# A change to a kernel

A Trainium2 kernel in raw Bass. Each change is traced through the code before it is run; then its result is given, and at the end why.

## The inputs

From the reference program:

~~~python
D_MODEL = 1024
BATCH = 1
SEQ = 512
DEPTH = 1
D_MIX = D_MODEL
D_ATT = D_MIX // 2
D_HYENA = D_MIX - D_ATT
DIFF_HEAD_DIM = 64
V_HEAD_DIM = 2 * DIFF_HEAD_DIM
N_DIFF_HEADS = D_ATT // V_HEAD_DIM
N_HYENA_GROUPS = 8
HYENA_GROUP_DIM = D_HYENA // N_HYENA_GROUPS
D_IN = 3 * D_ATT + 3 * D_HYENA
HYENA_SHORT_CONV = 3
HYENA_EMB_DIM = 33
HYENA_FILTER_ORDER = 64
HYENA_DECAY_TARGET = 1e-2
HYENA_FAST_DECAY = 0.3
HYENA_SLOW_DECAY = 1.5
D_FF = 2816
REL_BUCKETS = 32
REL_MAX_DIST = 128
Q_BLOCK = 128
RMS_EPS = 1e-6
kernel_name = "hymba_diffattn_hyena_macaron_encoder"
F32 = jnp.float32
_drawn_inputs = setup_inputs
def setup_inputs(seed: int = 0) -> dict:
    key = jax.random.key(seed)
    ks = iter(jax.random.split(key, 48))
    def nrm(shape, scale):
        return jax.random.normal(next(ks), shape, F32) * scale
    def gain(shape):
        return 1.0 + nrm(shape, 0.02)
    D, L, FO, E = D_MODEL, DEPTH, HYENA_FILTER_ORDER, HYENA_EMB_DIM
    return {
        "x": nrm((BATCH, SEQ, D), 1.0),
        "rel_bias": nrm((REL_BUCKETS, N_DIFF_HEADS), 0.2),
        "ffn1_norm": gain((L, D)),
        "ffn1_w_gate": nrm((L, D, D_FF), D ** -0.5),
        "ffn1_w_up": nrm((L, D, D_FF), D ** -0.5),
        "ffn1_w_down": nrm((L, D_FF, D), D_FF ** -0.5),
        "mix_norm": gain((L, D)),
        "w_in": nrm((L, D, D_IN), D ** -0.5),
        "lambda_q1": nrm((L, DIFF_HEAD_DIM), 0.1),
        "lambda_k1": nrm((L, DIFF_HEAD_DIM), 0.1),
        "lambda_q2": nrm((L, DIFF_HEAD_DIM), 0.1),
        "lambda_k2": nrm((L, DIFF_HEAD_DIM), 0.1),
        "diff_subln": gain((L, V_HEAD_DIM)),
        "hy_conv_w": nrm((L, HYENA_SHORT_CONV, 3 * D_HYENA), HYENA_SHORT_CONV ** -0.5),
        "hy_conv_b": nrm((L, 3 * D_HYENA), 0.02),
        "hy_f_w1": nrm((L, E, FO), E ** -0.5),
        "hy_f_b1": nrm((L, FO), 0.02),
        "hy_f_w2": nrm((L, FO, FO), FO ** -0.5),
        "hy_f_b2": nrm((L, FO), 0.02),
        "hy_f_w3": nrm((L, FO, FO), FO ** -0.5),
        "hy_f_b3": nrm((L, FO), 0.02),
        "hy_f_w4": nrm((L, FO, 2 * D_HYENA), FO ** -0.5),
        "hy_f_freq": gain((L, FO)),
        "hy_bias": nrm((L, D_HYENA), 1.0),
        "hy_out_norm": gain((L, D_HYENA)),
        "w_out": nrm((L, D_MIX, D), D_MIX ** -0.5),
        "ffn2_norm": gain((L, D)),
        "ffn2_w_gate": nrm((L, D, D_FF), D ** -0.5),
        "ffn2_w_up": nrm((L, D, D_FF), D ** -0.5),
        "ffn2_w_down": nrm((L, D_FF, D), D_FF ** -0.5),
        "final_norm": gain((D,)),
    }
def setup_inputs(seed=0):
    import zlib
    import numpy as np
    out = dict(_drawn_inputs(seed))
    spreads = {}
    factors = {'ffn1_norm': 4.617,
     'lambda_k1': 8.0,
     'lambda_q2': 8.0,
     'diff_subln': 7.276,
     'hy_conv_b': 2.856,
     'hy_f_b1': 3.487,
     'hy_f_b2': 3.319,
     'hy_f_b3': 2.706,
     'hy_f_freq': 5.004,
     'hy_out_norm': 5.692,
     'ffn2_norm': 8.0,
     'final_norm': 2.777}
    for name, (base, spread) in spreads.items():
        noise = np.random.default_rng([zlib.crc32(name.encode()), seed]).standard_normal(out[name].shape)
        drawn = base * np.exp(spread * noise) if base else spread * noise
        out[name] = __import__('jax').numpy.asarray(drawn.astype(out[name].dtype))
    for name, factor in factors.items():
        out[name] = (out[name] * factor).astype(out[name].dtype)
    return out
~~~

## The kernel

This version passes the check below. Parts that the changes do not touch are left out, as marked.

~~~python
from contextlib import ExitStack
import math
import numpy as np
import concourse.bass as bass
from concourse import mybir
F32 = mybir.dt.float32
F32R = mybir.dt.float32r
ALU = mybir.AluOpType
ACT = mybir.ActivationFunctionType
AX = mybir.AxisListType
P = 128
D = 1024
S = 512
FF = 2816
KD = D // P
NF = FF // P
NT = S // P
HEADS = 4
DK = 64
NG = 4
# ... lines 21 to 34 left out
N_MIX = N_DOWN1 + 3 * KD
N_OUT = N_MIX + 6 * HEADS
N_FF2 = N_OUT + KD
N_DOWN2 = N_FF2 + 2 * NF
N_END = N_DOWN2 + 3 * KD
assert all(n % RAW == 0 for n in (N_DOWN1, N_MIX, N_OUT, N_FF2, N_DOWN2, N_END))
X_BANKS = (4, 5, 6, 1, 3, 7, 4, 5)
KEPT_BY_ACT = 2
WARM = 10
# ... lines 44 to 58 stand in the diff
for _name, _n in (("ffn1_norm", KD), ("mix_norm", KD), ("ffn2_norm", KD), ("final_norm", KD),
                  ("conv_w", 36), ("conv_b", 12), ("hy_out_norm", NG),
                  ("subln", 1)):
# ... lines 62 to 67 left out
def build(nc, a, out):
    ctx = ExitStack()
    with ctx:
# ... lines 71 to 89 left out
        ident, _ = place("ident", [P, P])
# ... lines 91 to 93 left out
        eps, _ = place("eps", [P, 1])
# ... lines 95 to 98 left out
        mix_r, _ = place("mix_r", [P, 48])
# ... lines 100 to 123 left out
        bias, bias_at = place("bias", [P, 2, bias_w])
        q_t, q_t_at = place("q_t", [P, S])
        k_t, k_t_at = place("k_t", [P, S])
        v_t, _ = place("v_t", [P, S])
        v_nat, _ = place("v_nat", [P, NT, P])
# ... lines 129 to 156 left out
        squares_h, _ = place("squares_h", [P, NG, S], at=hdiff_at)
# ... lines 158 to 174 left out
        bank = [ctx.enter_context(nc.psum_tensor(f"bank{i}", [P, S], F32)) for i in range(8)]
# ... lines 176 to 190 left out
        x_turned, resid_set, resid_sq, ssq_added, x_hi_made, x_split = (
            sem(n) for n in ("x_turned", "resid_set", "resid_sq", "ssq_added", "x_hi_made", "x_split"))
# ... lines 193 to 202 left out
        proj_read, score_sum, logit_set, prob_set, attn_set, r0_set = (
            sem(n) for n in ("proj_read", "score_sum", "logit_set", "prob_set", "attn_set", "r0_set"))
        v_turned, v_set, attn_turned, attn_t_set, pv_sum, att_sq, att_o_set = (
            sem(n) for n in ("v_turned", "v_set", "attn_turned", "attn_t_set", "pv_sum", "att_sq", "att_o_set"))
# ... lines 207 to 210 left out
        ends_zero, long_odd, long_sum, long_half, long_read, hy_o_set = (
            sem(n) for n in ("ends_zero", "long_odd", "long_sum", "long_half", "long_read", "hy_o_set"))
        hy_sq, hy_col_sum, hy_root, hy_inv, hy_wide, hy_spread, hy_scaled, mh_hi_made, mh_split = (
            sem(n) for n in ("hy_sq", "hy_col_sum", "hy_root", "hy_inv", "hy_wide", "hy_spread", "hy_scaled",
                             "mh_hi_made", "mh_split"))
        att_col_sum, att_mean, att_root, att_inv, att_spread, att_scaled, ma_hi_made, ma_split, out_sum = (
            sem(n) for n in ("att_col_sum", "att_mean", "att_root", "att_inv", "att_spread", "att_scaled",
# ... lines 218 to 220 left out
        dve_chain = sem("dve_chain")
        def wait(eng, s, count):
            if not (isinstance(count, int) and count <= 0):
                eng.wait_ge(s, count)
        def number(n0, stride=0, i=0):
# ... lines 226 to 230 left out
        GAIN = ["ffn1_norm", "mix_norm", "ffn2_norm", "final_norm"]
# ... lines 232 to 235 left out
        def _(sp):
            def load(src, kb, n0, stride=0, i=0):
                slot = n0 % RAW
                wait(sp, w_split, number(n0 - RAW + 1, stride, i))
                dst = raw[:, slot, 0:kb, :]
                if src.shape[1] != kb:
                    dst = dst.rearrange("p (k j) c -> p k (j c)", j=2)
                sp.dma_start(dst, src).then_inc(raw_landed[slot], 16)
            def others():
                sp.dma_start(z_t[:], a["c_z"]).then_inc(mlp_landed, 16)
                with nc.allow_non_contiguous_dma(reason="columns of constants"):
                    for k, name in enumerate(("hy_f_b1", "hy_f_b2", "hy_f_b3", "hy_f_freq")):
                        sp.dma_start(mlp_c[:, k:k + 1], a[name].rearrange("o f -> f o")).then_inc(mlp_landed, 16)
                    for name, key in (("mix_norm", "mix_norm"), ("ffn2_norm", "ffn2_norm"),
                                      ("conv_b", "hy_conv_b"), ("hy_out_norm", "hy_out_norm"),
                                      ("subln", "diff_subln")):
                        src = a[key].rearrange("o (k p) -> p (o k)", p=P)
                        sp.dma_start(cols[:, COLS[name]:COLS[name] + src.shape[1]], src).then_inc(cols_landed, 16)
# ... lines 254 to 268 left out
            def mlp_weights():
                sp.wait_ge(lam_dot, 2)
                for dst, name in ((w1, "hy_f_w1"), (w2, "hy_f_w2"), (w3, "hy_f_w3")):
                    sp.dma_start(dst[:], a[name][0]).then_inc(mlp_landed, 16)
# ... lines 273 to 314 left out
            for n, (part, pair) in enumerate(OUT_TILES):
                load(w[:, 4 * part:4 * part + 4, 2 * pair * P:2 * (pair + 1) * P], KD, N_OUT + n)
                if n == 1:
                    sp.wait_ge(resid_saved, 16)
                    sp.wait_ge(long_sum, NG)
# ... lines 320 to 330 left out
        def _(pool):
            nc.gpsimd.memset(ones[:], 1.0).then_inc(consts_set, 1)
            nc.gpsimd.memset(eps[:], EPS).then_inc(consts_set, 1)
# ... lines 334 to 338 left out
            def squares(s):
                wait(pool, ssq_summed, s - 1)
# ... lines 341 to 352 left out
            pool.wait_ge(w_used, N_MIX)
            nc.gpsimd.memset(zpad[:], 0.0).then_inc(pads_set, 1)
            for h in range(HEADS):
                wait(pool, logit_set, 2 * NT * (h - 1))
                toeplitz = bass.AP(vec_dram.tensor, vec_dram.offset + h * 2 * S, [[1, P], [1, bias_w]])
                pool.dma_start(bias[:, h % 2, :], toeplitz).then_inc(bias_landed[h % 2], 16)
# ... lines 359 to 361 left out
        def _(act):
            act.dma_start(ident[:], a["c_ident"]).then_inc(ident_landed, 16)
            act.dma_start(gain_rows[:], a["ffn1_norm"].rearrange("o (k p) -> (o k) p", p=P)).then_inc(gain_landed, 16)
            def split(kb, n0, stride=0, i=0):
                slot, half = n0 % RAW, n0 % SPLIT
                act.wait_ge(raw_landed[slot], number(16 * (n0 // RAW + 1), 16 * stride // RAW, i))
                wait(act, w_used, number(n0 - SPLIT + 1, stride, i))
                nc.scalar.copy(w_hi[:, half, 0:kb, :], raw[:, slot, 0:kb, :]).then_inc(w_hi_made, 1)
            def resid_block(s, j, stride=0, i=0):
                at = number(j, stride, i)
                act.wait_ge(resid_set, number(KD * (s - 1) + j + 1, stride, i))
                act.wait_ge(ssq_added, number((KD + 1) * (s - 1) + j + 1, stride, i))
                nc.scalar.activation(sq[:, j % 2, :], resid[:, at, :], ACT.Square).then_inc(resid_sq, 1)
                if s < 3:
                    nc.scalar.activation(x_hi[:, at, :], resid[:, at, :], ACT.Copy,
                                         scale=cols[:, bass.ds(at + COLS[GAIN[s]], 1)]).then_inc(x_hi_made, 1)
            def root(s):
                act.wait_ge(ssq_summed, s)
                nc.scalar.activation(x_r[:, 4:8], bank[7][:, 0:NT], ACT.Sqrt, bias=eps[:], scale=1.0 / D).then_inc(root_made, 1)
# ... lines 381 to 383 left out
            def gate_up(ffn, n_first, i, first=False):
                for b in range(2):
# ... lines 386 to 401 left out
                    wait(act, h_made, number(f0 - 1, 2, i))
# ... lines 403 to 406 left out
                    nc.scalar.copy(h_hi[:, number(b, 2, i), :], bank[2 + b][:]).then_inc(h_hi_made, 1)
# ... lines 408 to 415 left out
            def x_high(j):
                act.wait_ge(x_turned, j + 1)
                nc.scalar.activation(x_hi[:, j, :], bank[X_BANKS[j]][:], ACT.Copy,
                                     scale=col("ffn1_norm", j)).then_inc(x_hi_made, 1)
            def x_keep(j):
                act.wait_ge(x_split, j + 1)
                nc.scalar.copy(resid[:, j, :], bank[X_BANKS[j]][:]).then_inc(x_kept_act, 1)
            def x_squares(t0, t1):
                for t in range(t0, t1):
                    wait(act, x_sq, t)
                    nc.scalar.activation(sq[:].rearrange("p b s -> p (b s)"), x_nat[:, t, :], ACT.Square,
                                         accum_out=x_r[:, t:t + 1]).then_inc(x_sq, 1)
            def x_roots():
                act.wait_ge(x_sq, NT)
                nc.scalar.activation(x_r[:, 4:8], x_r[:, 0:4], ACT.Sqrt, bias=eps[:], scale=1.0 / D).then_inc(x_root, 1)
# ... lines 431 to 451 left out
            act.wait_ge(w_used, N_MIX)
# ... lines 453 to 457 left out
            def exps(h, qb):
                for c in range(2):
                    n = 2 * (NT * h + qb) + c
                    act.wait_ge(logit_set, n + 1)
                    wait(act, attn_set, NT * h + qb)
                    at = 16 + 2 * (NT * h + qb) + c
                    nc.scalar.activation(prob[:, c, :], logit[:, c, :], ACT.Exp, bias=stat[:, c:c + 1],
                                         scale=-1.0, accum_out=stat[:, at:at + 1]).then_inc(prob_set, 1)
            def tap(n):
                m, g = SEQ[n]
                act.wait_ge(proj_read, n + 1)
                if m > 3:
                    wait(act, vx_set, g)
                dst = x0c[:, g, :] if m == 3 else conv[:, m - 4, :]
                nc.scalar.activation(dst, zpad[:, m - 3, 1:S + 1], ACT.Identity, bias=col("conv_b", 4 * (m - 3) + g),
                                     scale=col("conv_w", 12 + 4 * (m - 3) + g)).then_inc(tap_set, 1)
            def kernel_even(k):
                act.wait_ge(kern_sum, k + 1)
                nc.scalar.copy(ksig[:, k, :], bank[4 + 2 * (k % 2)][:]).then_inc(kern_even, 1)
            def turned_values(g):
                act.wait_ge(vx_turned, g + 1)
                nc.scalar.copy(vx_nat[:, :, g * P:(g + 1) * P],
                               bank[4 + g][:].rearrange("p (t c) -> p t c", t=NT)).then_inc(vx_nat_set, 1)
            def qk_high(h, m):
                hi, src = ((q_hi, q_t), (k_hi, k_t))[m]
                act.wait_ge(proj_read, TILE_OF[m, h] + 1)
# ... lines 484 to 490 stand in the diff
                    act.wait_ge(attn_turned, NT * h + kt + 1)
                    nc.scalar.copy(attn_t[:, kt, :], bank[4 + kt % 2][:]).then_inc(attn_t_set, 1)
            def attended(h):
                act.wait_ge(pv_sum, h + 1)
                nc.scalar.activation(attn_t[:, 0, :], bank[6][:], ACT.Square).then_inc(att_sq, 1)
                nc.scalar.copy(att_o[:, h, :], bank[6][:]).then_inc(att_o_set, 1)
            def forward_even(f):
                if f:
                    act.wait_ge(dft_sum, 8)
                for k in range(2):
                    act.wait_ge(dft_sum, 4 * f + 2 * k + 1)
                    nc.scalar.copy((sig0, sig1)[f][:, 2 * k, :], bank[FORWARD_BANKS[2 * k]][:]).then_inc(spec_even, 1)
            def long_sines(g):
                if g == 0:
                    act.wait_ge(ends_zero, 1)
                act.wait_ge(long_odd, g + 1)
                wait(act, long_read, g - 1)
                nc.scalar.copy(conv[:, g % 2, 1:FQ + 1], bank[6][:, 0:FQ]).then_inc(long_half, 1)
# ... lines 509 to 526 stand in the diff
            def hy_high(g):
                act.wait_ge(hy_scaled, g + 1)
                nc.scalar.activation(mh_hi[:, g, :], hy_o[:, g, :], ACT.Copy, scale=col("hy_out_norm", g)).then_inc(mh_hi_made, 1)
            def att_high(h):
                act.wait_ge(att_scaled, h + 1)
                nc.scalar.activation(ma_hi[:, h, :].rearrange("p (t q) -> p t q", t=NT), back_to_front(att_o[:, h, :]),
                                     ACT.Copy, scale=col("subln")).then_inc(ma_hi_made, 1)
            split(8, N_MIX + 1)
# ... lines 535 to 584 left out
            split(8, N_MIX + 21)
            tap(19)
            exps(2, 2)
            split(8, N_MIX + 22)
            exps(2, 3)
            qk_high(3, 0)
            attn_turns(2, (0, 1))
            split(8, N_MIX + 23)
            qk_high(3, 1)
            attn_turns(2, (2, 3))
# ... lines 595 to 628 stand in the diff
            att_high(2)
            split(8, N_OUT + 3)
            att_roots(1)
            split(8, N_OUT + 4)
            att_high(3)
            for n in range(4, KD):
                split(8, N_OUT + n + 1)
                resid_block(2, 2 * (n - 4))
                resid_block(2, 2 * (n - 4) + 1)
            gate_up(1, N_FF2, 0, first=True)
# ... lines 639 to 643 left out
            nc.scalar.activation(rcol[:, 0:NT], bank[7][:, 0:NT], ACT.Sqrt, bias=eps[:], scale=1.0 / D).then_inc(col_root, 1)
            act.wait_ge(rcol_set, 1)
            for t in range(NT):
                act.wait_ge(fin_turned, 2 * t + 1)
                nc.scalar.activation(o_nat[:, t, 0:4 * P], bank[2 * t][:], ACT.Copy, scale=rcol[:, 4 + t:5 + t]).then_inc(out_even, 1)
        @block.vector
        def _(dve):
# ... lines 651 to 655 left out
            def split(kb, n0, stride=0, i=0):
                slot, half = n0 % RAW, n0 % SPLIT
                dve.wait_ge(w_hi_made, number(n0 + 1, stride, i))
                nc.vector.tensor_tensor(w_lo[:, half, 0:kb, :], raw[:, slot, 0:kb, :],
                                        w_hi[:, half, 0:kb, :].bitcast(F32), ALU.subtract).then_inc(w_split, 1)
            def resid_add(s, j, stride=0, i=0):
                at = number(j, stride, i)
                per = PER_BLOCK[s]
                if s == 2:
                    if j % 2 == 0:
                        dve.wait_ge(out_sum, j // 2 + 1)
                    else:
                        dve.wait_ge(w_used, N_OUT + OUT_TILES.index((0, j // 2)) + 1)
                    dve.wait_ge(resid_back, 16)
                    acc = bank[OUT_BANKS[j // 2][j % 2]][:]
                else:
                    dve.wait_ge(w_used, number(N_STAGE[s] + per * (j + 1), per * stride, i))
# ... lines 673 to 678 left out
            def x_low(j):
                dve.wait_ge(x_hi_made, j + 1)
                nc.vector.scalar_tensor_tensor(x_lo[:, j, :], bank[X_BANKS[j]][:], col("ffn1_norm", j),
                                               x_hi[:, j, :].bitcast(F32), ALU.mult, ALU.subtract).then_inc(x_split, 1)
            def x_inverse():
                dve.wait_ge(x_root, 1)
                nc.vector.reciprocal(x_r[:, 8:12], x_r[:, 4:8]).then_inc(x_inv, 1)
# ... lines 686 to 689 left out
            def resid_split(s, j, stride=0, i=0):
                at = number(j, stride, i)
                dve.wait_ge(x_hi_made, number(KD * s + j + 1, stride, i))
                nc.vector.scalar_tensor_tensor(x_lo[:, at, :], resid[:, at, :], cols[:, bass.ds(at + COLS[GAIN[s]], 1)],
                                               x_hi[:, at, :].bitcast(F32), ALU.mult, ALU.subtract).then_inc(x_split, 1)
            def invert(s):
                dve.wait_ge(root_made, s)
                nc.vector.reciprocal(x_r[:, 8:12], x_r[:, 4:8]).then_inc(tok_inv, 1)
# ... lines 698 to 798 left out
            def project(n):
                m, g = SEQ[n]
                dve.wait_ge(w_used, N_MIX + n + 1)
                src, r = bank[n % 2][:], rinv[:]
                dst = (q_t, k_t, v_t)[m][:] if m < 3 else zpad[:, m - 3, 1:S + 1]
                if m == 0:
                    src, r = (x.rearrange("p (t q) -> p t q", t=NT) for x in (src, r))
                    dst = back_to_front(dst)
                nc.vector.tensor_tensor(dst, src, r, ALU.mult).then_inc(proj_read, 1)
            def split_qk(h, m):
                dve.wait_ge(qk_hi_made, 2 * h + m + 1)
                lo, src, hi = ((q_lo, q_t, q_hi), (k_lo, k_t, k_hi))[m]
                nc.vector.tensor_tensor(lo[:], src[:], hi[:].bitcast(F32), ALU.subtract).then_inc(qk_split, 1)
            def filters(t):
# ... lines 813 to 815 left out
                wait(dve, filt_set, 2 * t)
# ... lines 817 to 825 left out
            def taps(n):
                m, g = SEQ[n]
                dst = x0c[:, g, :] if m == 3 else conv[:, m - 4, :]
                dve.wait_ge(tap_set, TAPPED.index(n) + 1)
                link(nc.vector.scalar_tensor_tensor(dst, zpad[:, m - 3, 0:S], col("conv_w", 4 * (m - 3) + g), dst, ALU.mult, ALU.add))
                link(nc.vector.scalar_tensor_tensor(dst, zpad[:, m - 3, 2:S + 2], col("conv_w", 24 + 4 * (m - 3) + g), dst,
                                                    ALU.mult, ALU.add))
                if m == 5:
                    link(nc.vector.tensor_tensor(zpad[:, 2, 1:S + 1], conv[:, 0, :], conv[:, 1, :], ALU.mult))
                    z = zpad[:, 2, :]
                    back_from = lambda at: bass.AP(z.tensor, z.offset + at, [z.ap[0], [-1, FQ]])
                    nc.vector.tensor_tensor(vx[:, g, 0:FQ], z[:, 1 + FQ:1 + S], back_from(1 + FQ), ALU.add)
                    nc.vector.tensor_tensor(vx[:, g, FQ:S], back_from(1 + S), z[:, 1:1 + FQ], ALU.subtract).then_inc(vx_set, 1)
            def logits(h, qb):
                if qb == 0:
                    dve.wait_ge(bias_landed[h % 2], 16 * (h // 2 + 1))
                for c in range(2):
                    n = 2 * (NT * h + qb) + c
                    dve.wait_ge(score_sum, n + 1)
                    wait(dve, prob_set, n - 1)
# ... lines 846 to 848 left out
            def combine(h, qb):
# ... lines 850 to 858 left out
                if qb == NT - 1:
                    sums = stat[:, 16 + 2 * NT * h:16 + 2 * NT * (h + 1)].rearrange("p (t c) -> p t c", c=2)
                    nc.vector.reciprocal(stat[:, 48 + NT * h:48 + NT * (h + 1)], sums[:, :, 0]).then_inc(r0_set, 1)
            def kernel_spectrum(k):
# ... lines 863 to 865 left out
                dst = kern_p if k < 2 else kern_q
# ... lines 867 to 871 left out
                nc.vector.tensor_tensor(dst[:, 2 + f, :], x, y, ALU.subtract).then_inc(kern_set, 1)
# ... lines 873 to 925 left out
            def long_read_out(g):
                dve.wait_ge(long_half, g + 1)
                dve.wait_ge(long_sum, g + 1)
                b, c, o = bank[INV_BANKS[g]][:], conv[:, g % 2, :], hy_o[:, g, :]
                def pick(ap, at, *dims):
                    return bass.AP(ap.tensor, ap.offset + at, [ap.ap[0], *dims])
                nc.vector.tensor_tensor(pick(o, FQ, [2, P], [1, 2]), pick(b, 0, [1, P], [P + 1, 2]), pick(c, 0, [1, P], [P + 1, 2]),
                                        ALU.add)
                nc.vector.tensor_tensor(pick(o, FQ - 1, [-2, P], [-1, 2]), pick(b, P + 1, [1, P], [-P, 2]),
                                        pick(c, P + 1, [1, P], [-P, 2]), ALU.subtract).then_inc(long_read, 1)
# ... lines 936 to 945 stand in the diff
            def hy_low(g):
                dve.wait_ge(mh_hi_made, g + 1)
                nc.vector.scalar_tensor_tensor(mh_lo[:, g, :], hy_o[:, g, :], col("hy_out_norm", g), mh_hi[:, g, :].bitcast(F32),
                                               ALU.mult, ALU.subtract).then_inc(mh_split, 1)
            def att_means(h):
                dve.wait_ge(att_col_sum, h + 1)
                dve.wait_ge(r0_set, h + 1)
                mean, r0 = stat[:, 64 + NT * h:64 + NT * (h + 1)], stat[:, 48 + NT * h:48 + NT * (h + 1)]
# ... lines 954 to 960 stand in the diff
                nc.vector.tensor_tensor(inv, inv, stat[:, 48 + NT * h0:48 + NT * h1], ALU.mult).then_inc(att_inv, 1)
            def att_scale(h):
                dve.wait_ge(att_spread, h + 1)
# ... lines 964 to 1067 left out
            split(8, N_MIX + 22)
# ... lines 1069 to 1071 left out
            split(8, N_MIX + 23)
            logits(3, 0)
            combine(3, 0)
            project(22)
# ... lines 1076 to 1104 stand in the diff
            att_inverse(0)
            for h in range(3):
                att_scale(h)
            split(8, N_OUT + 2)
# ... lines 1109 to 1111 left out
            split(8, N_OUT + 3)
# ... lines 1113 to 1126 left out
            down(3, 1, last=True)
            dve.wait_ge(col_root, 1)
            nc.vector.reciprocal(rcol[:, 4:8], rcol[:, 0:4]).then_inc(rcol_set, 1)
            dve.wait_ge(rcol_set, 1)
            for t in range(NT):
                dve.wait_ge(fin_turned, 2 * t + 2)
# ... lines 1133 to 1139 stand in the diff
                for k, (hi, lo) in enumerate(operand):
                    if ready:
                        pe.wait_ge(ready[0], ready[1] + k + 1)
# ... lines 1143 to 1150 stand in the diff
            def sum_squares(s):
                pe.wait_ge(ssq_added, (KD + 1) * s + 1)
                for t in range(NT):
                    ins = nc.tensor.matmul(bank[7][:, t:t + 1], ssq[:, t * P:(t + 1) * P], ones[:, 0:1], start=True, stop=True)
                ins.then_inc(ssq_summed, 1)
            def spread_tokens(s):
                pe.wait_ge(tok_inv, s)
                for t in range(NT):
                    ins = nc.tensor.matmul(bank[7][:, t * P:(t + 1) * P], x_r[:, 8 + t:9 + t].to_broadcast([P, P]), ident[:],
                                           start=True, stop=True)
                ins.then_inc(tok_spread, 1)
            def gate_up(ffn, n_first, i, first=False):
                for b in range(2):
                    f0 = NF * ffn + b
                    n = n_first + 2 * b
                    if first and ffn == 0:
# ... lines 1167 to 1173 stand in the diff
                    wait(pe, h_split, number(f0 - 1, 2, i))
                    tile(bank[b][:], x_ops, n, 4, i, ready=(x_split, 16 * ffn) if first and b == 0 else None)
# ... lines 1176 to 1182 stand in the diff
                        mlp((4 * i + j) // 2)
                    wait(pe, resid_set, number(KD * (s - 1) + j - 1, 4, i))
                    for c, (k0, kb) in enumerate(CHUNKS):
                        tile(bank[4 + j % 2][:], h_ops[k0:k0 + kb], N_STAGE[s] + 3 * j + c, 12, i,
                             first=c == 0, last=c == 2,
                             ready=(h_split, NF * (s // 2) + k0) if first and j == 0 else None)
            def mlp(k):
                src = (z_t, act3, act3)[k][:]
                if k == 0:
                    pe.wait_ge(mlp_landed, 16 * 8)
                wait(pe, mlp_act, k)
                nc.tensor.matmul(bank[6][0:FO, :], (w1, w2, w3)[k][:], src, start=True, stop=True).then_inc(mlp_sum, 1)
            def x_turn(k):
                pe.wait_ge(x_landed[k], 16)
                for j in (2 * k, 2 * k + 1):
                    if j >= 6:
                        pe.wait_ge(x_kept_act, j - 5)
                        pe.wait_ge(x_split, j - 5)
# ... lines 1201 to 1203 left out
            def x_part(n, ks):
                for k in ks:
                    pe.wait_ge(x_split, k + 1)
# ... lines 1207 to 1212 left out
            def x_spreads():
# ... lines 1214 to 1224 left out
            nc.tensor.transpose(bank[2][:, 0:KD], gain_rows[:], ident[0:KD, 0:KD]).then_inc(gain_turned, 1)
# ... lines 1226 to 1236 left out
            for i in range(4):
                gate_up(0, N_FF1, i, first=i == 0)
            pe.wait_ge(late_landed, 32)
            for k in range(2):
                nc.tensor.matmul(bank[4 + k][0:HEADS, :], rel[:], onehot[:, k * S:(k + 1) * S],
                                 start=True, stop=True).then_inc(vec_sum, 1)
            with pe.Fori(4, NF // 2) as i:
                gate_up(0, N_FF1, i)
# ... lines 1245 to 1253 stand in the diff
                    part, block = slice(DK * c, DK * (c + 1)), slice(qb * P, (qb + 1) * P)
                    nc.tensor.matmul(bank[2 + c][:], q_hi[part, block], k_hi[part, :], start=True, stop=False)
                    nc.tensor.matmul(bank[2 + c][:], q_hi[part, block], k_lo[part, :], start=False, stop=False)
                    nc.tensor.matmul(bank[2 + c][:], q_lo[part, block], k_hi[part, :], start=False,
# ... lines 1258 to 1261 left out
            def filters(t):
                if t == 1:
                    pe.wait_ge(root_made, 1)
                wait(pe, filt_read, 2 * (t - 1))
# ... lines 1266 to 1268 left out
            def kernel_sums(k):
                f = k % 2
                pe.wait_ge(filt_set, 2 * NT)
                wait(pe, kern_set, k - 1)
# ... lines 1273 to 1277 left out
            def turn_values(g):
                pe.wait_ge(kern_set, (3, 3, 4, 4)[g])
                pe.wait_ge(vx_set, g + 1)
                for t in range(NT):
                    ins = nc.tensor.transpose(bank[4 + g][:, t * P:(t + 1) * P], vx[:, g, of_parity(t)], ident[:])
                ins.then_inc(vx_turned, 1)
            def turn_v(h):
# ... lines 1285 to 1293 stand in the diff
                wait(pe, spec_read, f)
                for k, table in enumerate((cos_u, cos_u, sin_u, sin_u)):
                    part = slice(f * P, (f + 1) * P)
                    ins = nc.tensor.matmul(bank[FORWARD_BANKS[k]][:], table[:, k % 2, part], vx_nat[:, (0, 2, 1, 3)[k], :],
                                           start=True, stop=k > 0)
                    if k == 0:
                        ins = nc.tensor.matmul(bank[FORWARD_BANKS[k]][:], end_u[:, part], vx_nat[0:1, 1, :], start=False, stop=True)
                    ins.then_inc(dft_sum, 1)
            def turn(h, kt):
                wait(pe, attn_t_set, NT * h + kt - 1)
# ... lines 1304 to 1307 left out
            def attend_turns(h):
                pe.wait_ge(spec_read, 2)
                if h == 3:
                    pe.wait_ge(long_read, NG)
                pe.wait_ge(attn_set, NT * (h + 1))
                turn(h, 0)
                turn(h, 1)
            def attend(h):
                wait(pe, att_o_set, h)
                pe.wait_ge(v_set, h + 1)
                for kt in range(NT):
                    pe.wait_ge(attn_t_set, NT * h + kt + 1)
                    ins = nc.tensor.matmul(bank[6][:], v_nat[:, kt, :], attn_t[:, kt, :], start=kt == 0, stop=kt == NT - 1)
                    if kt + 2 < NT:
                        turn(h, kt + 2)
# ... lines 1323 to 1329 stand in the diff
                    at = NT * h + t
                    ins = nc.tensor.matmul(bank[7][:, at:at + 1], attn_t[:, 0, t * P:(t + 1) * P], ones[:, 0:1],
                                           start=True, stop=True)
                ins.then_inc(att_col_sum, 1)
            def att_spreads(h):
                pe.wait_ge(att_inv, 1 if h < 3 else 2)
# ... lines 1336 to 1342 stand in the diff
                    at = 96 + NT * h + t
                    ins = nc.tensor.matmul(bank[ATT_BANKS[h]][:, t * P:(t + 1) * P], stat[:, at:at + 1].to_broadcast([P, P]), ident[:],
                                           start=True, stop=True)
                ins.then_inc(att_spread, 1)
            def inverse(g):
# ... lines 1348 to 1354 stand in the diff
                    nc.tensor.matmul(bank[6][:, 0:P], kern_p[:, f, part], sin_i[:, f, 0:P], start=f == 0, stop=False)
                for f in range(2):
                    ins = nc.tensor.matmul(bank[6][:, P:2 * P], kern_p[:, 2 + f, part], sin_i[:, f, P:], start=False, stop=f == 1)
                ins.then_inc(long_odd, 1)
                for f in range(2):
                    nc.tensor.matmul(dst[:, 0:P + 1], kern_q[:, f, part], cos_i[:, f, 0:P + 1], start=f == 0, stop=False)
                for f in range(2):
                    ins = nc.tensor.matmul(dst[:, P + 1:2 * P + 1], kern_q[:, 2 + f, part], cos_i[:, f, P + 1:], start=False, stop=f == 1)
                ins.then_inc(long_sum, 1)
# ... lines 1364 to 1373 stand in the diff
                                           halves[:, 0:P:64], start=True, stop=True)
                ins.then_inc(hy_col_sum, 1)
            def spread(g):
                pe.wait_ge(hy_wide, g + 1)
                if g < 2:
                    pe.wait_ge(logit_set, 2 * NT * HEADS)
                else:
                    pe.wait_ge(hy_scaled, g - 1)
                for t in range(NT):
                    ins = nc.tensor.matmul(bank[SPREAD_BANKS[g]][:, t * P:(t + 1) * P], squares_h[:, g, t * P:(t + 1) * P], ident[:],
                                           start=True, stop=True)
                ins.then_inc(hy_spread, 1)
            def out_half(n, jj):
                part, pair = OUT_TILES[n]
                pe.wait_ge(w_split, N_OUT + n + 1)
                if part and jj == 0:
                    if pair == 1:
                        pe.wait_ge(hy_scaled, NG)
                    elif pair == 2:
                        pe.wait_ge(attn_t_set, NT * HEADS)
                    elif pair == 3:
                        pe.wait_ge(att_o_set, HEADS)
                if part and pair == 3 and jj:
                    pe.wait_ge(att_scaled, HEADS)
                hi, lo = ((ma_hi, ma_lo), (mh_hi, mh_lo))[part]
                half = n % SPLIT
                dst = bank[OUT_BANKS[pair][jj]][:]
                for k in range(4):
                    if part:
# ... lines 1403 to 1405 left out
                    nc.tensor.matmul(dst, w_hi[:, half, 2 * k + jj, :], hi[:, k, :], start=part == 1 and k == 0, stop=False)
                    nc.tensor.matmul(dst, w_hi[:, half, 2 * k + jj, :], lo[:, k, :], start=False, stop=False)
                    ins = nc.tensor.matmul(dst, w_lo[:, half, 2 * k + jj, :], hi[:, k, :], start=False, stop=part == 0 and k == 3)
                if jj:
# ... lines 1410 to 1416 stand in the diff
                    for jj in range(2):
                        dst = bank[OUT_BANKS[0][jj]][:]
# ... lines 1419 to 1433 stand in the diff
            filters(1)
            project(3)
            filters(2)
# ... lines 1437 to 1455 left out
            scores(0, 1)
            project(11)
            scores(0, 2)
# ... lines 1459 to 1465 stand in the diff
            project(14)
            scores(1, 1)
            turn_v(1)
            project(15)
            scores(1, 2)
# ... lines 1471 to 1477 stand in the diff
            project(18)
            scores(2, 1)
            turn_v(2)
            project(19)
            scores(2, 2)
# ... lines 1483 to 1511 stand in the diff
            att_sums(3)
            out_tile(2)
# ... lines 1514 to 1517 left out
            gate_up(1, N_FF2, 0, first=True)
# ... lines 1519 to 1593 left out
~~~

## The check

Each version is built for the chip and then run in the instruction-level simulator with its race detector on. The run must end, and the outputs must be finite and agree with the reference within bounds. A version can fail by a data race, a semaphore race, a deadlock, NaN or inf, wrong values, a read of memory that it has not written, or a refusal by the build. The simulator fills memory that was never written with NaN and refuses most reads of bytes that still belong to an earlier tile.

## Change 1, to the kernel above

~~~diff
--- before.py
+++ after.py
@@ -44,15 +44,16 @@
 OUT_TILES = [(1, 0), (1, 1), (1, 2), (1, 3), (0, 0), (0, 1), (0, 2), (0, 3)]
 OUT_BANKS = [(0, 1), (2, 3), (4, 5), (6, 7)]
 SEQ = [(4, 0), (5, 0), (4, 1), (5, 1), (4, 2), (5, 2), (4, 3), (5, 3)]
-SEQ += [(m, h) for h in range(HEADS) for m in (0, 1, 2, 3)]
+SEQ += [(m, h) for h in range(HEADS) for m in ((0, 1, 2, 3) if h < 3 else (0, 1, 3, 2))]
 TILE_OF = {mg: n for n, mg in enumerate(SEQ)}
 TAPPED = [n for n, (m, g) in enumerate(SEQ) if m >= 3]
 FQ = S // 2
 FORWARD_BANKS = (4, 5, 6, 7)
-INV_BANKS = (4, 5, 4, 5)
+INV_BANKS = (4, 5, 1, 4)
+TURN_BANKS = (7, 7, 7, 6)
 SPREAD_BANKS = (2, 3, 2, 3)
 ATT_BANKS = (6, 7, 6, 7)
-ROOTS = ((0, 3), (3, 4))
+ATT_ROOTS = ((0, 3), (3, 4))
 LEAST = 3.0e38
 COLS = {}
 _at = 0
@@ -484,7 +485,7 @@
                 nc.scalar.copy(hi[:], src[:]).then_inc(qk_hi_made, 1)
             def v_natural(h):
                 act.wait_ge(v_turned, h + 1)
-                nc.scalar.copy(v_nat[:], bank[7][:].rearrange("p (t c) -> p t c", t=NT)).then_inc(v_set, 1)
+                nc.scalar.copy(v_nat[:], bank[TURN_BANKS[h]][:].rearrange("p (t c) -> p t c", t=NT)).then_inc(v_set, 1)
             def attn_turns(h, kts):
                 wait(act, att_col_sum, h)
                 for kt in kts:
@@ -509,18 +510,16 @@
             def mix_square(g):
                 act.wait_ge(hy_o_set, g + 1)
                 nc.scalar.activation(squares_h[:, g, :], hy_o[:, g, :], ACT.Square).then_inc(hy_sq, 1)
-            def hy_roots(part):
-                g0, g1 = ROOTS[part]
-                act.wait_ge(hy_col_sum, g1)
-                src = bank[7][:, 16 + 8 * g0:16 + 8 * g1]
-                nc.scalar.activation(mix_r[:, 8 * g0:8 * g1], src, ACT.Sqrt, bias=eps[:], scale=1.0 / 64).then_inc(hy_root, 1)
+            def hy_roots():
+                act.wait_ge(hy_col_sum, NG)
+                nc.scalar.activation(mix_r[:, 0:8 * NG], bank[7][:, 16:16 + 8 * NG], ACT.Sqrt, bias=eps[:], scale=1.0 / 64).then_inc(hy_root, 1)
             def att_roots(part):
-                h0, h1 = ROOTS[part]
+                h0, h1 = ATT_ROOTS[part]
                 act.wait_ge(att_mean, h1)
                 nc.scalar.activation(stat[:, 80 + NT * h0:80 + NT * h1], stat[:, 64 + NT * h0:64 + NT * h1], ACT.Sqrt,
                                      bias=eps[:], scale=1.0 / P).then_inc(att_root, 1)
             def hy_widen(g):
-                act.wait_ge(hy_inv, 1 if g < 3 else 2)
+                act.wait_ge(hy_inv, 1)
                 few = mix_r[:, 8 * g:8 * g + 8]
                 nc.scalar.copy(squares_h[:, g, :].rearrange("p (c w) -> p c w", w=64),
                                bass.AP(few.tensor, few.offset, [few.ap[0], [1, 8], [0, 64]])).then_inc(hy_wide, 1)
@@ -595,34 +594,33 @@
             attended(2)
             exps(3, 0)
             split(8, N_OUT)
+            tap(22)
+            long_sines(0)
             exps(3, 1)
-            v_natural(3)
-            long_sines(0)
             long_sines(1)
+            long_sines(2)
             mix_square(0)
             exps(3, 2)
-            long_sines(2)
+            long_sines(3)
             mix_square(1)
-            long_sines(3)
             mix_square(2)
             exps(3, 3)
-            hy_roots(0)
+            mix_square(3)
+            hy_roots()
             att_roots(0)
             hy_widen(0)
             hy_widen(1)
+            split(8, N_OUT + 1)
             attn_turns(3, (0, 1))
-            split(8, N_OUT + 1)
-            tap(23)
-            attn_turns(3, (2, 3))
             hy_widen(2)
-            mix_square(3)
+            hy_widen(3)
+            v_natural(3)
             hy_high(0)
             hy_high(1)
-            attended(3)
-            hy_roots(1)
-            hy_widen(3)
             hy_high(2)
             hy_high(3)
+            attn_turns(3, (2, 3))
+            attended(3)
             split(8, N_OUT + 2)
             att_high(0)
             att_high(1)
@@ -936,10 +934,9 @@
             def gate_long(g):
                 dve.wait_ge(long_read, g + 1)
                 nc.vector.tensor_tensor(hy_o[:, g, :], hy_o[:, g, :], x0c[:, g, :], ALU.mult).then_inc(hy_o_set, 1)
-            def hy_inverse(part):
-                g0, g1 = ROOTS[part]
-                dve.wait_ge(hy_root, part + 1)
-                nc.vector.reciprocal(mix_r[:, 8 * g0:8 * g1], mix_r[:, 8 * g0:8 * g1]).then_inc(hy_inv, 1)
+            def hy_inverse():
+                dve.wait_ge(hy_root, 1)
+                nc.vector.reciprocal(mix_r[:, 0:8 * NG], mix_r[:, 0:8 * NG]).then_inc(hy_inv, 1)
             def hy_scale(g):
                 dve.wait_ge(hy_spread, g + 1)
                 nc.vector.tensor_tensor(hy_o[:, g, :], hy_o[:, g, :], bank[SPREAD_BANKS[g]][:], ALU.mult).then_inc(hy_scaled, 1)
@@ -954,7 +951,7 @@
                 link(nc.vector.tensor_tensor(mean, bank[7][:, NT * h:NT * (h + 1)], r0, ALU.mult))
                 nc.vector.tensor_tensor(mean, mean, r0, ALU.mult).then_inc(att_mean, 1)
             def att_inverse(part):
-                h0, h1 = ROOTS[part]
+                h0, h1 = ATT_ROOTS[part]
                 dve.wait_ge(att_root, part + 1)
                 inv = stat[:, 96 + NT * h0:96 + NT * h1]
                 link(nc.vector.reciprocal(inv, stat[:, 80 + NT * h0:80 + NT * h1]))
@@ -1076,29 +1073,28 @@
             logits(3, 1)
             split(8, N_OUT)
             combine(3, 1)
+            taps(22)
             long_read_out(0)
             gate_long(0)
             long_read_out(1)
             gate_long(1)
+            long_read_out(2)
             logits(3, 2)
+            gate_long(2)
             combine(3, 2)
             att_means(2)
-            long_read_out(2)
-            gate_long(2)
+            long_read_out(3)
             logits(3, 3)
-            long_read_out(3)
+            gate_long(3)
             combine(3, 3)
-            hy_inverse(0)
+            hy_inverse()
             project(23)
+            split(8, N_OUT + 1)
             hy_scale(0)
-            split(8, N_OUT + 1)
             hy_scale(1)
-            taps(23)
-            gate_long(3)
             hy_low(0)
             hy_low(1)
             hy_scale(2)
-            hy_inverse(1)
             hy_low(2)
             hy_scale(3)
             hy_low(3)
@@ -1133,7 +1129,7 @@
                 nc.vector.tensor_scalar(o_nat[:, t, 4 * P:], bank[2 * t + 1][:], rcol[:, 4 + t:5 + t], None, ALU.mult).then_inc(out_odd, 1)
         @block.tensor
         def _(pe):
-            def tile(dst, operand, n0, stride=0, i=0, first=True, last=True, ready=None, between=None, at=KD // 2):
+            def tile(dst, operand, n0, stride=0, i=0, first=True, last=True, ready=None, between=None):
                 half = n0 % SPLIT
                 pe.wait_ge(w_split, number(n0 + 1, stride, i))
                 kb = len(operand)
@@ -1143,8 +1139,8 @@
                     nc.tensor.matmul(dst, w_hi[:, half, k, :], hi, start=first and k == 0, stop=False)
                     nc.tensor.matmul(dst, w_hi[:, half, k, :], lo, start=False, stop=False)
                     ins = nc.tensor.matmul(dst, w_lo[:, half, k, :], hi, start=False, stop=last and k == kb - 1)
-                    if between and k == at:
-                        between()
+                    if between and k in between:
+                        between[k]()
                 ins.then_inc(w_used, 1)
             x_ops = [(x_hi[:, k, :], x_lo[:, k, :]) for k in range(KD)]
             h_ops = [(h_hi[:, k, :], h_lo[:, k, :]) for k in range(NF)]
@@ -1167,7 +1163,7 @@
                         if b == 0:
                             continue
                         pe.wait_ge(x_kept, 2)
-                        tile(bank[1][:], x_ops, 2, between=x_spreads)
+                        tile(bank[1][:], x_ops, 2, between={KD // 2: x_spreads})
                         pe.wait_ge(x_kept, 3)
                         tile(bank[3][:], x_ops, 3)
                         continue
@@ -1176,7 +1172,7 @@
                     if first and b == 0:
                         sum_squares(2 * ffn)
                     tile(bank[2 + b][:], x_ops, n + 1, 4, i,
-                         between=(lambda: spread_tokens(2 * ffn)) if first and b == 0 else None)
+                         between={KD // 2: lambda: spread_tokens(2 * ffn)} if first and b == 0 else None)
             def down(s, i, first=False, mlps=False):
                 for j in range(4):
                     if mlps and 4 * i + j in (1, 3, 5):
@@ -1245,9 +1241,11 @@
             pe.wait_ge(vec_set, 2)
             down(1, 0, first=True, mlps=True)
             down(1, 1, mlps=True)
-            def project(n, between=None, at=KD // 2):
+            def project(n, between=None):
                 wait(pe, proj_read, n - 1)
-                tile(bank[n % 2][:], x_ops, N_MIX + n, ready=(x_split, KD) if n == 0 else None, between=between, at=at)
+                if n == 23:
+                    pe.wait_ge(long_read, 3)
+                tile(bank[n % 2][:], x_ops, N_MIX + n, ready=(x_split, KD) if n == 0 else None, between=between)
             def scores(h, qb):
                 for c in range(2):
                     wait(pe, logit_set, 2 * (NT * h + qb) + c - 1)
@@ -1285,9 +1283,12 @@
                 pe.wait_ge(proj_read, TILE_OF[2, h] + 1)
                 pe.wait_ge(spec_read, 2)
                 wait(pe, v_set, h)
-                wait(pe, att_mean, h - 1)
+                if h == 3:
+                    pe.wait_ge(long_half, NG)
+                else:
+                    wait(pe, att_mean, h - 1)
                 for t in range(NT):
-                    ins = nc.tensor.transpose(bank[7][:, t * P:(t + 1) * P], v_t[:, t * P:(t + 1) * P], ident[:])
+                    ins = nc.tensor.transpose(bank[TURN_BANKS[h]][:, t * P:(t + 1) * P], v_t[:, t * P:(t + 1) * P], ident[:])
                 ins.then_inc(v_turned, 1)
             def forward(f):
                 pe.wait_ge(vx_nat_set, NG)
@@ -1323,7 +1324,7 @@
                 ins.then_inc(pv_sum, 1)
             def att_sums(h):
                 pe.wait_ge(att_sq, h + 1)
-                pe.wait_ge(v_set, min(h + 2, HEADS))
+                pe.wait_ge(v_set, min(h + 2, 3))
                 if h == HEADS - 1:
                     pe.wait_ge(att_scaled, 3)
                 for t in range(NT):
@@ -1336,7 +1337,7 @@
                 if h == 0:
                     pe.wait_ge(att_o_set, HEADS)
                 if h == 1:
-                    pe.wait_ge(hy_root, 2)
+                    pe.wait_ge(hy_root, 1)
                 if h == 2:
                     pe.wait_ge(att_scaled, 1)
                 for t in range(NT):
@@ -1348,7 +1349,8 @@
                 pe.wait_ge(spec_set, 2)
                 pe.wait_ge(attn_t_set, NT * 3)
                 pe.wait_ge(att_o_set, 3)
-                wait(pe, long_read, g - 1)
+                if g == 3:
+                    pe.wait_ge(long_read, 1)
                 dst, part = bank[INV_BANKS[g]], slice(g * P, (g + 1) * P)
                 wait(pe, long_half, g)
                 for f in range(2):
@@ -1364,10 +1366,8 @@
             def hy_sums(g):
                 pe.wait_ge(hy_sq, g + 1)
                 if g == 0:
-                    pe.wait_ge(v_set, HEADS)
-                    pe.wait_ge(att_mean, 3)
-                if g == 3:
-                    pe.wait_ge(hy_root, 1)
+                    pe.wait_ge(v_set, 3)
+                    pe.wait_ge(att_mean, 2)
                 for t in range(NT):
                     at = 16 + 8 * g + 2 * t
                     ins = nc.tensor.matmul(bank[7][:, at:at + 2], squares_h[:, g, t * P:(t + 1) * P],
@@ -1410,7 +1410,7 @@
                     ins.then_inc(w_used, 1)
                 elif not part:
                     ins.then_inc(out_sum, 1)
-            def first_out(between):
+            def first_out():
                 pe.wait_ge(w_split, N_OUT + 1)
                 for k in range(4):
                     pe.wait_ge(mh_split, k + 1)
@@ -1419,15 +1419,13 @@
                         nc.tensor.matmul(dst, w_hi[:, 0, 2 * k + jj, :], mh_hi[:, k, :], start=k == 0, stop=False)
                         nc.tensor.matmul(dst, w_hi[:, 0, 2 * k + jj, :], mh_lo[:, k, :], start=False, stop=False)
                         ins = nc.tensor.matmul(dst, w_lo[:, 0, 2 * k + jj, :], mh_hi[:, k, :], start=False, stop=False)
-                    if k == 1:
-                        between()
                 ins.then_inc(w_used, 1)
             def out_tile(n):
                 out_half(n, 0)
                 out_half(n, 1)
             project(0)
             sum_squares(1)
-            project(1, between=lambda: spread_tokens(1))
+            project(1, between={KD // 2: lambda: spread_tokens(1)})
             project(2)
             pe.wait_ge(filt_landed, 16 * 5)
             filters(0)
@@ -1459,7 +1457,7 @@
             turn_v(0)
             project(12)
             scores(0, 3)
-            project(13, between=lambda: attend_turns(0), at=6)
+            project(13, between={6: lambda: attend_turns(0)})
             attend(0)
             pe.wait_ge(qk_split, 4)
             scores(1, 0)
@@ -1471,7 +1469,7 @@
             att_sums(0)
             project(16)
             scores(1, 3)
-            project(17, between=lambda: attend_turns(1), at=6)
+            project(17, between={6: lambda: attend_turns(1)})
             attend(1)
             pe.wait_ge(qk_split, 6)
             scores(2, 0)
@@ -1483,29 +1481,29 @@
             att_sums(1)
             project(20)
             scores(2, 3)
-            project(21, between=lambda: attend_turns(2), at=6)
+            project(21, between={6: lambda: attend_turns(2)})
             attend(2)
             pe.wait_ge(qk_split, 8)
             scores(3, 0)
             project(22)
             inverse(0)
             scores(3, 1)
-            turn_v(3)
             inverse(1)
+            inverse(2)
             scores(3, 2)
             att_sums(2)
-            inverse(2)
             inverse(3)
+            hy_sums(0)
             scores(3, 3)
-            for g in range(3):
-                hy_sums(g)
-            project(23, between=lambda: attend_turns(3), at=6)
+            hy_sums(1)
+            project(23, between={1: lambda: hy_sums(2), 4: lambda: hy_sums(3), 6: lambda: attend_turns(3)})
             spread(0)
             spread(1)
+            turn_v(3)
+            spread(2)
+            first_out()
+            spread(3)
             attend(3)
-            hy_sums(3)
-            spread(2)
-            first_out(between=lambda: spread(3))
             for h in range(3):
                 att_spreads(h)
             out_tile(1)
~~~

### Trace

1. Hunks in order.
- `SEQ`: for head 3, tile 22 becomes m=3 and tile 23 becomes v. `INV_BANKS` becomes (4,5,1,4), `TURN_BANKS` is (7,7,7,6), and `ROOTS` is renamed `ATT_ROOTS`.
- ACT `v_natural` reads `TURN_BANKS[h]`. `hy_roots` becomes one Sqrt over `bank[7][:,16:48]`, and `hy_widen` waits for `hy_inv` 1.
- The ACT program order for head 3 is changed.
- DVE has one `hy_inverse`, `att_inverse` uses `ATT_ROOTS`, and its program order is changed.
- PE: `between` is now a dict. `project(23)` waits for `long_read` 3. `turn_v(3)` waits for `long_half` 4. `att_sums` uses `min(h+2, 3)`. `att_spreads(1)` waits for `hy_root` 1. `inverse` waits for `long_read` only at g=3. `hy_sums(0)` waits for `v_set` 3 and `att_mean` 2.
- `first_out` loses its `between` call, and the PE order of head 3 is changed.

2. Tile numbering: `SEQ[22]=(3,3)` and `SEQ[23]=(2,3)`. `project(22)` on DVE writes `zpad[:,0,1:S+1]`, and ACT `tap(22)` waits for `proj_read` 23. `TAPPED` is built from `SEQ`, so `taps(22)` finds its index. ACT `tap(19)` precedes ACT `split(8, N_MIX + 22)`, whose `w_hi_made` the DVE split awaits before `project(22)`. The old ACT reader of `zpad` is therefore done. `project(23)` writes `v_t`, whose reader `turn_v(2)` is earlier on PE than the matmuls that the `w_used` wait covers. This part is sound.

3. Could bank 1 be overwritten by `inverse(2)` while DVE `project(21)` reads it? `pe.wait_ge(qk_split, 8)` precedes `scores(3, 0)`. The eighth `qk_split` needs `qk_hi_made` 8, which needs `proj_read` 22, so the read has finished. Afterwards `project(23)` writes bank 1 and waits for `long_read` 3, which follows `long_read_out(2)`. Both sides of bank 1 are closed.

4. Bank 4 in `inverse(3)`: its former content is g=0, read by `long_read_out(0)`, and `long_read` 1 covers that. Bank 6 between inverses is covered by `wait(pe, long_half, g)`, with values 0,1,2,3. `attend_turns(3)` waits for `long_read` 4 before writing banks 4 and 5.

5. Bank 6 for `turn_v(3)`: `long_half` 4 means that `long_sines(3)` has read it, and `proj_read` 24 means that `v_t` is set. `attend(3)` waits for `v_set` 4 before reusing bank 6. ACT's `v_natural(3)` overwrites `v_nat` after `v_turned` 4, which follows `attend(2)` on PE. No clash.

6. Bank 7: does anything order DVE `att_means(2)`, which reads columns 8 to 11, before PE `hy_sums(0)`, which writes columns 16 to 23? The waits are `hy_sq` 1, `v_set` 3 and `att_mean` 2. The intervening `inverse(3)` adds `long_read` 1 and `long_half` 3. None of them needs `att_mean` 3: on DVE `att_means(2)` stands after `combine(3, 2)`, later than `gate_long(0)`. The columns are disjoint but the bank and quadrants are the same. The Trainium skill's PSUM page says that two engines collide by bank and quadrant, not by address. This is a possible bank conflict, depending on timing. DVE must first finish `combine(3, 2)`, while PE runs the eight matmuls of `inverse(3)`.

7. Progress through the middle of head 3. DVE `combine(3, 1)` needs `exps(3, 1)`, which stands behind `long_sines(0)`, satisfied by `inverse(0)`. `long_sines(2)` needs `long_odd` 3 and `long_read` 1, and both come without later ACT work. `exps(3, 2)` needs `logits(3, 2)`, which follows `long_read_out(2)`, fed by `long_half` 3. `long_sines(3)` needs `inverse(3)`, behind `att_sums(2)`, whose `att_sq` 3 is old. `logits(3, 3)` follows `long_read_out(3)`, fed by `long_half` 4. No cycle here.

8. `project(23)` on PE runs `hy_sums(2)` at k=1, `hy_sums(3)` at k=4 and `attend_turns(3)` at k=6. `hy_sq` 4 needs `gate_long(3)`, then ACT `mix_square(3)` after `exps(3, 3)`; all are reachable. `attn_set` 16 needs `combine(3, 3)`, which precedes `hy_inverse()` on DVE. `hy_roots` gets `hy_col_sum` 4. `project(23)` finishes. `att_spreads(1)` with `hy_root` 1 now matches the single increment.

9. The tail. PE order is `spread(0)`, `spread(1)`, `turn_v(3)`, `spread(2)`, `first_out()`, `spread(3)`, `attend(3)`.
- `spread(0)` and `spread(1)` need `hy_wide` 1 and 2 and `logit_set` 32, all available.
- `turn_v(3)` needs `proj_read` 24: DVE `project(23)` follows `hy_inverse()`, so it is met.
- `spread(2)` needs `hy_wide` 3, behind `attn_turns(3, (0, 1))`, fed by `attn_turned` 14, and `hy_scaled` 1. Both are met, and `hy_spread` is now 3.

10. `first_out()` runs `for k in range(4): pe.wait_ge(mh_split, k + 1)`.
- k=0 waits for 1: `hy_low(0)`, after `hy_scale(1)` and ACT `hy_high(0)`. ACT reaches that after `v_natural(3)`, fed by `turn_v(3)`. Met.
- k=1 waits for 2: `hy_low(1)`, met.
- k=2 waits for 3: `hy_scale(2)` uses `hy_spread` 3, then `hy_high(2)` and `hy_low(2)`. Met.
- k=3 waits for 4. The fourth increment is `hy_low(3)`, which stands after `hy_scale(3)` on DVE and needs `mh_hi_made` 4. `hy_scale(3)` executes `dve.wait_ge(hy_spread, 4)`.

11. Who supplies `hy_spread` 4? Only `spread(g)` increments it, once per call, and the fourth call `spread(3)` stands after `first_out()` on PE. The old body ran `between()` at k == 1, with `between=lambda: spread(3)`, before the wait at k == 3; the diff removes that call. PE is therefore held at `mh_split` 4 with the value 3, and DVE at `hy_spread` 4 with the value 3. ACT is held in `hy_high(3)` at `hy_scaled` 4 with the value 3. Could another increment of `mh_split` break this? Among the printed lines only `hy_low` has one, called for g = 0 to 3, and the passing counts need exactly four. The cycle is closed on every schedule.

12. Ranking: the circular wait PE → `hy_low(3)` → `hy_scale(3)` → `spread(3)` → PE does not depend on timing. The bank 7 overlap of step 6 comes earlier in the program, but its columns are disjoint and it needs an actual overlap or a bank-level ordering check. The forecast is a hang in `first_out`, with a reported bank conflict as the alternative.

Verdict before the run: it deadlocks (chance of passing: 2 in 100).

### Result

The version failed with a data race.

~~~text
PsumBankConflict: PSUM bank conflict (core 0): DVE READ(bank7) and the earlier PE WRITE(bank7) both use PSUM bank 7, partitions 0-31, and nothing orders them: the earlier instruction is PE instruction #2456 and engine DVE is only synchronized with PE instructions through #2444.
Prior Instruction I-4893 :  PE Matmult out=[dt.float32@bank7_set+22:[[512, 128], [1, 2]]] in=[dt.float32@halves_57_set:[[128, 128], [64, 2]], dt.float32@squares_h_116_set+384:[[2048, 128], [1, 128]]] start_tensor_calc=True stop_tensor_calc=True tile_size=(128, 128) tile_position=(0, 0)  update:S[hy_col_sum]++1
Current Instruction I-2384 : DVE TensorTensor wait:S[r0_set]>=3 out=[dt.float32@stat_117_set+72:[[256, 128], [1, 4]]] in=[dt.float32@bank7_set+8:[[512, 128], [1, 4]], dt.float32@stat_117_set+56:[[256, 128], [1, 4]]] op=AluOpType.mult  update:S[dve_chain]++1
~~~

## Trying a fix

Step 6: PE #2456 is the last matmul of `hy_sums(0)`, and DVE in `att_means(2)` is synchronized only through #2444, the end of `att_sums(2)`; PE must wait for `att_mean` 3. Steps 10 and 11 found the hidden deadlock: `spread(3)` must precede `first_out()`.

~~~diff
--- before.py
+++ after.py
@@ -1368,5 +1368,5 @@
                 if g == 0:
                     pe.wait_ge(v_set, 3)
-                    pe.wait_ge(att_mean, 2)
+                    pe.wait_ge(att_mean, 3)
                 for t in range(NT):
                     at = 16 + 8 * g + 2 * t
@@ -1502,6 +1502,6 @@
             turn_v(3)
             spread(2)
+            spread(3)
             first_out()
-            spread(3)
             attend(3)
             for h in range(3):
~~~

`att_means(2)` needs only earlier PE work, so waiting for `att_mean` 3 closes no cycle. `spread(3)` needs `hy_wide` 4, which ACT gives before `v_natural(3)`, and `hy_scaled` 2, fed by the first two spreads. `first_out()` can then receive `mh_split` 4. The remaining risk is memory shared through placements in left-out lines, since `turn_v(3)` and its reads of `v_t` now come after `long_sum` 4. Chance of passing: 77 in 100.

The patched version passed the check.

The pass shows that the two edits together clear the check; neither was tested alone, the hang never appeared in a run, and the patched version was not run on a chip. The patch cures both faults. PE no longer starts `hy_sums(0)` before `att_means(2)` has finished, and `first_out()` no longer starts ahead of `spread(3)`. Restoring the `between()` call at `k == 1` would also open the cycle.

## Why change 1 failed

What protected bank 7 before change 1 was `pe.wait_ge(att_mean, 3)` in `hy_sums(0)`, which the change lowered to 2. The rule comes from the message and from the Trainium skill's PSUM page: different engines conflict by bank and quadrant, even on disjoint columns.

A chip can be harmed too: where the accesses overlap in time, that page gives `PSUM_COLLISION`, status 1004, and mostly wrong data for the reader. Such an overlap was not run.

The trace in hindsight. Step 6 found the exact pair and the missing `att_mean` 3. Step 12 ranked it too low. The condition that it named, "an actual overlap or a bank-level ordering check", was met by the check itself: its race detector reports the bank conflict because "nothing orders them", so no lucky timing is needed and disjoint columns do not help. Step 6's "possible bank conflict, depending on timing" holds for a chip, not for that check.

Step 12 also ranked the hang first although PE issues `hy_sums(0)` before `project(23)` and long before `first_out()`. The printed PE order showed that the conflict is met first.

The circular wait of steps 10 and 11 follows from the code, but the message does not show it and no run reached it. The patched version does not have it, because `spread(3)` now precedes `first_out()`.

To carry over. When an access to a PSUM bank that another engine also uses is moved, or a wait before it is lowered or dropped, check that some chain of waits still orders it against the other engine's reads and writes in the same bank and quadrant, disjoint columns included. Under this check, an unordered pair whose two accesses are both reached before a certain hang is reported first.
